# How the GpSimd engine starts each unit's running row sum in the forgetting-attention stage

A Trainium2 kernel in raw Bass, reviewed for correctness before it was run.

## The reference

~~~python
import jax, jax.numpy as jnp
from jax import lax
import numpy as np
D_MODEL = 1024
BATCH = 1
SEQ = 2048
DEPTH = 1
EPS = 1e-6
HEAD_DIM = 64
LRU_WIDTH = 384
LRU_BLOCKS = 6
LRU_BLOCK = LRU_WIDTH // LRU_BLOCKS
CONV_WIDTH = 4
LRU_C = 8.0
FOX_HEADS = 6
FOX_WIDTH = FOX_HEADS * HEAD_DIM
Q_BLOCK = 128
GLA_HEADS = 4
GLA_DK = 64
GLA_DV = 64
GLA_KW = GLA_HEADS * GLA_DK
GLA_VW = GLA_HEADS * GLA_DV
GLA_RANK = 16
GLA_TAU = 16.0
GLA_CHUNK = 64
D_MIX = LRU_WIDTH + FOX_WIDTH + GLA_VW
SPLIT_SIZES = (LRU_WIDTH, LRU_WIDTH, FOX_WIDTH, FOX_WIDTH, FOX_WIDTH, FOX_HEADS,
               GLA_KW, GLA_KW, GLA_VW, GLA_RANK, GLA_VW)
D_IN = sum(SPLIT_SIZES)
D_FF = -(-8 * D_MODEL // (3 * 256)) * 256
N_MOD = 6
kernel_name = 'hybrid_rglru_fox_gla_block'
def rms_norm(x, gain):
    xf = x.astype(jnp.float32)
    y = xf * lax.rsqrt(jnp.mean(xf * xf, axis=-1, keepdims=True) + EPS)
    return (y * gain.astype(jnp.float32)).astype(x.dtype)
def causal_depthwise_conv(x, w, b):
    S = x.shape[1]
    K = w.shape[0]
    xp = jnp.pad(x, ((0, 0), (K - 1, 0), (0, 0)))
    out = xp[:, K - 1:K - 1 + S] * w[K - 1] + b
    for j in range(K - 1):
        out = out + xp[:, j:j + S] * w[j]
    return out
def rg_lru(x, w_r, b_r, w_i, b_i, lam):
    B, S, _ = x.shape
    xb = x.reshape(B, S, LRU_BLOCKS, LRU_BLOCK)
    r = jax.nn.sigmoid(jnp.einsum('bsnd,nde->bsne', xb, w_r).reshape(B, S, LRU_WIDTH) + b_r)
    i = jax.nn.sigmoid(jnp.einsum('bsnd,nde->bsne', xb, w_i).reshape(B, S, LRU_WIDTH) + b_i)
    log_a = (-LRU_C * r.astype(jnp.float32) * jax.nn.softplus(-lam.astype(jnp.float32)))
    a = jnp.exp(log_a)
    mult = jnp.sqrt(-jnp.expm1(2.0 * log_a))
    u = mult * (i * x).astype(jnp.float32)
    def combine(left, right):
        a1, b1 = left
        a2, b2 = right
        return a1 * a2, a2 * b1 + b2
    _, h = lax.associative_scan(combine, (a, u), axis=1)
    return h.astype(x.dtype)
def forgetting_attention(q, k, v, f_logit, b_f, q_gain, k_gain):
    B, S, _ = q.shape
    q = rms_norm(q.reshape(B, S, FOX_HEADS, HEAD_DIM), q_gain).transpose(0, 2, 1, 3)
    k = rms_norm(k.reshape(B, S, FOX_HEADS, HEAD_DIM), k_gain).transpose(0, 2, 1, 3)
    v = v.reshape(B, S, FOX_HEADS, HEAD_DIM).transpose(0, 2, 1, 3)
    log_f = jax.nn.log_sigmoid((f_logit + b_f).astype(jnp.float32))
    cum = jnp.cumsum(log_f, axis=1).transpose(0, 2, 1)
    scale = HEAD_DIM ** -0.5
    k_pos = jnp.arange(S)
    def one_block(start):
        qb = lax.dynamic_slice_in_dim(q, start, Q_BLOCK, axis=2)
        cb = lax.dynamic_slice_in_dim(cum, start, Q_BLOCK, axis=2)
        s = (jnp.einsum('bhqd,bhkd->bhqk', qb, k).astype(jnp.float32) * scale
             + cb[..., :, None] - cum[..., None, :])
        q_pos = start + jnp.arange(Q_BLOCK)
        s = jnp.where(k_pos[None, :] <= q_pos[:, None], s, -jnp.inf)
        p = jax.nn.softmax(s, axis=-1)
        return jnp.einsum('bhqk,bhkd->bhqd', p.astype(v.dtype), v)
    starts = jnp.arange(S // Q_BLOCK) * Q_BLOCK
    o = lax.map(one_block, starts)
    return o.transpose(1, 0, 3, 2, 4).reshape(B, S, FOX_WIDTH)
def gated_linear_attention(q, k, v, low, g, w_alpha, b_alpha, out_gain):
    B, S, _ = q.shape
    nc = S // GLA_CHUNK
    def to_chunks(t, d):
        return t.reshape(B, nc, GLA_CHUNK, GLA_HEADS, d).transpose(0, 3, 1, 2, 4).astype(jnp.float32)
    log_alpha = jax.nn.log_sigmoid((low @ w_alpha + b_alpha).astype(jnp.float32)) / GLA_TAU
    qh = to_chunks(q, GLA_DK) * (GLA_DK ** -0.5)
    kh = to_chunks(k, GLA_DK)
    vh = to_chunks(v, GLA_DV)
    la = to_chunks(log_alpha, GLA_DK)
    bcum = jnp.cumsum(la, axis=3)
    b_last = bcum[..., -1:, :]
    q_dec = qh * jnp.exp(bcum)
    k_dec = kh * jnp.exp(-bcum)
    k_to_end = kh * jnp.exp(b_last - bcum)
    att = jnp.einsum('bhnid,bhnjd->bhnij', q_dec, k_dec)
    att = jnp.where(jnp.tril(jnp.ones((GLA_CHUNK, GLA_CHUNK), dtype=bool)), att, 0.0)
    o_intra = jnp.einsum('bhnij,bhnjv->bhniv', att, vh)
    kv = jnp.einsum('bhnjd,bhnjv->bhndv', k_to_end, vh)
    decay = jnp.exp(b_last[..., 0, :])
    def step(state, inp):
        dec, kv_n = inp
        return dec[..., None] * state + kv_n, state
    init = jnp.zeros((B, GLA_HEADS, GLA_DK, GLA_DV), jnp.float32)
    _, s_prev = lax.scan(step, init, (decay.transpose(2, 0, 1, 3), kv.transpose(2, 0, 1, 3, 4)))
    s_prev = s_prev.transpose(1, 2, 0, 3, 4)
    o_inter = jnp.einsum('bhnid,bhndv->bhniv', q_dec, s_prev)
    o = (o_intra + o_inter).transpose(0, 2, 3, 1, 4).reshape(B, S, GLA_HEADS, GLA_DV)
    o = rms_norm(o, out_gain).reshape(B, S, GLA_VW)
    return (o * jax.nn.silu(g.astype(jnp.float32))).astype(q.dtype)
def hybrid_layer(x, c_act, norm1_gain, norm2_gain, w_mod, b_mod, w_in, conv_w, conv_b,
                 lru_w_r, lru_b_r, lru_w_i, lru_b_i, lru_lambda, fox_b_f, fox_q_gain,
                 fox_k_gain, gla_w_alpha, gla_b_alpha, gla_out_gain, w_out,
                 ffn_w_gate_up, ffn_w_down):
    mod = (c_act @ w_mod + b_mod)[:, None, :]
    shift1, scale1, gate1, shift2, scale2, gate2 = jnp.split(mod, N_MOD, axis=-1)
    h = rms_norm(x, norm1_gain) * (1.0 + scale1) + shift1
    proj = h @ w_in
    (xa, ya, fq, fk, fv, ff, gq, gk, gv, glow, gg) = jnp.split(
        proj, np.cumsum(SPLIT_SIZES)[:-1].tolist(), axis=-1)
    xa = causal_depthwise_conv(xa, conv_w, conv_b)
    out_a = rg_lru(xa, lru_w_r, lru_b_r, lru_w_i, lru_b_i, lru_lambda) * jax.nn.gelu(ya)
    out_b = forgetting_attention(fq, fk, fv, ff, fox_b_f, fox_q_gain, fox_k_gain)
    out_c = gated_linear_attention(gq, gk, gv, glow, gg, gla_w_alpha, gla_b_alpha, gla_out_gain)
    mix = jnp.concatenate([out_a, out_b, out_c], axis=-1) @ w_out
    x = x + gate1 * mix
    h = rms_norm(x, norm2_gain) * (1.0 + scale2) + shift2
    gt, up = jnp.split(h @ ffn_w_gate_up, 2, axis=-1)
    x = x + gate2 * ((jax.nn.silu(gt) * up) @ ffn_w_down)
    return x
def setup_inputs(seed: int = 0) -> dict:
    key = jax.random.key(seed)
    ks = jax.random.split(key, 24)
    f32 = jnp.float32
    L = DEPTH
    def nrm(k, shape, fan_in, mult=1.0):
        return (jax.random.normal(k, shape, f32) * (mult * fan_in ** -0.5)).astype(f32)
    def gain(k, shape):
        return 1.0 + 0.02 * jax.random.normal(k, shape, f32)
    def small(k, shape):
        return 0.01 * jax.random.normal(k, shape, f32)
    a0 = jax.random.uniform(ks[12], (L, LRU_WIDTH), f32, minval=0.9, maxval=0.999)
    return {
        'x': jax.random.normal(ks[0], (BATCH, SEQ, D_MODEL), f32),
        'c': jax.random.normal(ks[1], (BATCH, D_MODEL), f32),
        'norm1_gain': gain(ks[2], (L, D_MODEL)),
        'norm2_gain': gain(ks[3], (L, D_MODEL)),
        'w_mod': nrm(ks[4], (L, D_MODEL, N_MOD * D_MODEL), D_MODEL, 0.5),
        'b_mod': small(ks[5], (L, N_MOD * D_MODEL)),
        'w_in': nrm(ks[6], (L, D_MODEL, D_IN), D_MODEL),
        'conv_w': nrm(ks[7], (L, CONV_WIDTH, LRU_WIDTH), CONV_WIDTH),
        'conv_b': small(ks[8], (L, LRU_WIDTH)),
        'lru_w_r': nrm(ks[9], (L, LRU_BLOCKS, LRU_BLOCK, LRU_BLOCK), LRU_BLOCK),
        'lru_b_r': small(ks[10], (L, LRU_WIDTH)),
        'lru_w_i': nrm(ks[11], (L, LRU_BLOCKS, LRU_BLOCK, LRU_BLOCK), LRU_BLOCK),
        'lru_b_i': small(ks[13], (L, LRU_WIDTH)),
        'lru_lambda': jnp.log(a0) - jnp.log1p(-a0),
        'fox_b_f': jax.random.uniform(ks[14], (L, FOX_HEADS), f32, minval=1.0, maxval=4.0),
        'fox_q_gain': gain(ks[15], (L, HEAD_DIM)),
        'fox_k_gain': gain(ks[16], (L, HEAD_DIM)),
        'gla_w_alpha': nrm(ks[17], (L, GLA_RANK, GLA_KW), GLA_RANK),
        'gla_b_alpha': small(ks[18], (L, GLA_KW)),
        'gla_out_gain': gain(ks[19], (L, GLA_DV)),
        'w_out': nrm(ks[20], (L, D_MIX, D_MODEL), D_MIX),
        'ffn_w_gate_up': nrm(ks[21], (L, D_MODEL, 2 * D_FF), D_MODEL),
        'ffn_w_down': nrm(ks[22], (L, D_FF, D_MODEL), D_FF),
    }
def reference(x, c, norm1_gain, norm2_gain, w_mod, b_mod, w_in, conv_w, conv_b,
              lru_w_r, lru_b_r, lru_w_i, lru_b_i, lru_lambda, fox_b_f, fox_q_gain,
              fox_k_gain, gla_w_alpha, gla_b_alpha, gla_out_gain, w_out,
              ffn_w_gate_up, ffn_w_down):
    c_act = jax.nn.silu(c)
    for l in range(DEPTH):
        x = hybrid_layer(x, c_act, norm1_gain[l], norm2_gain[l], w_mod[l], b_mod[l], w_in[l],
                         conv_w[l], conv_b[l], lru_w_r[l], lru_b_r[l], lru_w_i[l], lru_b_i[l],
                         lru_lambda[l], fox_b_f[l], fox_q_gain[l], fox_k_gain[l],
                         gla_w_alpha[l], gla_b_alpha[l], gla_out_gain[l], w_out[l],
                         ffn_w_gate_up[l], ffn_w_down[l])
    return x
_drawn_inputs = setup_inputs
def setup_inputs(seed=0):
    import zlib
    import numpy as np
    out = dict(_drawn_inputs(seed))
    spreads = {}
    factors = {'norm1_gain': 8.0,
     'norm2_gain': 30.571,
     'b_mod': 4.809,
     'conv_b': 47.222,
     'lru_b_r': 58.62,
     'lru_b_i': 54.409,
     'fox_q_gain': 53.002,
     'fox_k_gain': 42.829,
     'gla_w_alpha': 2.673,
     'gla_b_alpha': 64.0,
     'gla_out_gain': 23.784,
     'fox_b_f': 3.896}
    for name, (base, spread) in spreads.items():
        noise = np.random.default_rng([zlib.crc32(name.encode()), seed]).standard_normal(out[name].shape)
        drawn = base * np.exp(spread * noise) if base else spread * noise
        out[name] = __import__('jax').numpy.asarray(drawn.astype(out[name].dtype))
    for name, factor in factors.items():
        out[name] = (out[name] * factor).astype(out[name].dtype)
    return out
~~~

## The kernel before

This version passed the check below.

Parts that the change does not touch are left out, as marked.

~~~python
from contextlib import ExitStack
import numpy as np
import concourse.bass as bass
from concourse import mybir
F32 = mybir.dt.float32
F32R = mybir.dt.float32r
U32 = mybir.dt.uint32
ALU = mybir.AluOpType
ACT = mybir.ActivationFunctionType
AX = mybir.AxisListType
P = 128
D_MODEL = 1024
SEQ = 2048
EPS = 1e-6
HEAD_DIM = 64
LRU_WIDTH = 384
CONV_WIDTH = 4
LRU_C = 8.0
FOX_HEADS = 6
GLA_HEADS = 4
GLA_RANK = 16
GLA_TAU = 16.0
GLA_CHUNK = 64
D_FF = 2816
KD = D_MODEL // P
KF = D_FF // P
BLK = 512
NBLK = SEQ // BLK
LRU_T = LRU_WIDTH // P
FOX_T = FOX_HEADS * HEAD_DIM // P
GLA_T = GLA_HEADS * HEAD_DIM // P
T_XA, T_YA = 0, LRU_T
T_FQ = T_YA + LRU_T
T_FK, T_FV = T_FQ + FOX_T, T_FQ + 2 * FOX_T
T_GQ = T_FV + FOX_T
T_GK, T_GV, T_GG = T_GQ + GLA_T, T_GQ + 2 * GLA_T, T_GQ + 3 * GLA_T
T_MISC = T_GG + GLA_T
N_PROJ = T_MISC + 1
FF_ROW = 32
MIX_T = LRU_T + FOX_T + GLA_T
MASKED = -1.0e30
C_MEAN, C_HEAD, C_IDENT, C_CAUSAL, C_CAUSAL_T, C_CHUNK = range(6)
VEC = {}
# ... lines 44 to 49 left out
N_VEC = _at
MOD_COLS = 256
MOD_CHUNKS = 6 * D_MODEL // MOD_COLS
# ... lines 53 to 57 left out
def project_in_and_recur(nc, vec, mod, xT, w_mod, w_in, w_gates, consts, vec_in, proj, mix):
    PAD = CONV_WIDTH - 1
    FIRST_CHUNKS = 2 * D_MODEL // MOD_COLS
    PAIRS = N_PROJ // 2
    LRU_PAIR = 5
    CHUNKS_A_PAIR = (MOD_CHUNKS - FIRST_CHUNKS) // (LRU_PAIR - 1)
    assert CHUNKS_A_PAIR == 4 and T_XA == 0 and 2 * LRU_PAIR > T_YA + LRU_T and LRU_PAIR + 2 * LRU_T < PAIRS
    SOFTPLUS, LINKS = 5, PAD - 1 + 6
    with ExitStack() as ctx:
        sb = lambda n, s, d=F32: ctx.enter_context(nc.sbuf_tensor(n, s, d))
        ps = lambda n, s, d=F32: ctx.enter_context(nc.psum_tensor(n, s, d))
        sems = []
        def sem(n):
            sems.append(ctx.enter_context(nc.semaphore(n)))
            return sems[-1]
        two = lambda n: [sem(n + "_even"), sem(n + "_odd")]
        with nc.sbuf_tensor("x_late", [P, KD, SEQ], F32) as x_late:
# ... lines 75 to 128 left out
        with nc.Block() as block:
# ... lines 130 to 271 left out
            def _(dve):
# ... lines 273 to 304 left out
                FIRST_COLS = SCALE1 + KD
                SUMS = (KD - 1) * FIRST_CHUNKS + 1
# ... lines 307 to 317 left out
                for n in range(NBLK):
# ... lines 319 to 322 left out
                    if n >= 2:
                        dve.wait_ge(h_ready, n - 1)
                    nc.vector.tensor_tensor(xb, x_src(n), rstd[:, None, :].to_broadcast([P, KD, BLK]), ALU.mult).then_inc(xn_ready, 1)
                    if n + 1 < NBLK:
                        sum_squares(n + 1)
# ... lines 328 to 433 left out
def fox_operands(nc, vec, consts, fox_rows, proj, q_split, k_split, bias_split, v_nat):
    HEADS2 = 2 * FOX_HEADS
    TILES = 2 * FOX_T
    HALF = SEQ // 2
    HALVES = [(t, w) for t in range(TILES) for w in range(2)]
    with ExitStack() as ctx:
        sb = lambda n, s, d=F32: ctx.enter_context(nc.sbuf_tensor(n, s, d))
        ps = lambda n, s, d=F32: ctx.enter_context(nc.psum_tensor(n, s, d))
        sem = lambda n: ctx.enter_context(nc.semaphore(n))
# ... lines 443 to 453 left out
        ones_col = sb("fp_ones_col", [FF_ROW + FOX_HEADS, 1])
        ones_row = ones_col[FF_ROW:FF_ROW + FOX_HEADS].to_broadcast([FOX_HEADS, SEQ])
        gains = sb("fp_gains", [P, 2])
        banks = ps("fp_banks", [P, 8, BLK])
# ... lines 458 to 512 left out
                act.wait_ge(f_out, 48)
                for u, (t, w) in enumerate(HALVES):
                    act.wait_ge(normed, u + 1)
                    if u >= 2:
                        act.wait_ge(lo_done, u - 1)
                        act.wait_ge(hi_out[u % 2], 32 * (u // 2))
                    nc.scalar.activation(hi[:, u % 2], qk[:, t, cols(w)], ACT.Copy).then_inc(hi_done, 1)
            @block.vector
            def _(dve):
                nc.vector.tensor_scalar(gains[:, 0:1], vec[:, VEC["q_gain"]:VEC["q_gain"] + 1], HEAD_DIM ** -0.5, None, ALU.mult)
                nc.vector.tensor_copy(gains[:, 1:2], vec[:, VEC["k_gain"]:VEC["k_gain"] + 1])
                dve.wait_ge(f_out, 16)
                nc.vector.tensor_scalar(logit, logit, vec[FF_ROW:FF_ROW + FOX_HEADS, VEC["b_f"]:VEC["b_f"] + 1], None, ALU.add).then_inc(f_link, 1)
                dve.wait_ge(ln_done, 2)
                nc.vector.tensor_scalar(err, e_neg, 1.0, None, ALU.add).then_inc(f_link, 1)
                dve.wait_ge(ln_done, 3)
                nc.vector.scalar_tensor_tensor(out=err, in0=err, scalar=-1.0, in1=e_neg, op0=ALU.add, op1=ALU.subtract).then_inc(f_link, 1)
                dve.wait_ge(f_link, 3)
                nc.vector.tensor_scalar(e_neg, logit, 0.0, None, ALU.min).then_inc(f_link, 1)
                nc.vector.tensor_tensor(log1p, log1p, err, ALU.subtract).then_inc(f_link, 1)
                dve.wait_ge(f_link, 5)
                nc.vector.tensor_tensor(err, log1p, e_neg, ALU.subtract).then_inc(f_link, 1)
                dve.wait_ge(f_link, 6)
                dve.wait_ge(f_act, 1)
                nc.vector.tensor_tensor_scan(log1p, ones_row, err, 0.0, ALU.mult, ALU.add).then_inc(f_link, 1)
                dve.wait_ge(f_link, 7)
                nc.vector.tensor_copy(bias_hi, log1p).then_inc(f_hi, 1)
                dve.wait_ge(f_hi, 1)
                nc.vector.tensor_tensor(bias_lo, log1p, bias_hi.bitcast(F32), ALU.subtract).then_inc(f_hi, 1)
                for n in range(4 * FOX_T):
                    j, g = n // 4, n % 4
                    dve.wait_ge(v_hi_done, n + 1)
                    for h in range(2):
                        last = nc.vector.tensor_tensor(v_lo[:, 2 * j + h, 4 * g:4 * g + 4],
                                                       banks[:, 4 + n % 4].rearrange("p (t h d) -> p t h d", t=4, h=2)[:, :, h],
                                                       v_hi[:, 2 * j + h, 4 * g:4 * g + 4].bitcast(F32), ALU.subtract)
                    last.then_inc(v_lo_done, 1)
                dve.wait_ge(summed, 2 * TILES)
                nc.vector.tensor_scalar(mean, banks[0:HEADS2, 0:4].rearrange("p b n -> p (b n)"), EPS, None, ALU.add).then_inc(chain, 1)
                dve.wait_ge(ln_done, 5)
                nc.vector.tensor_tensor(newton, rstd, rstd, ALU.mult).then_inc(chain, 1)
                dve.wait_ge(chain, 2)
                nc.vector.tensor_tensor(newton, newton, mean, ALU.mult).then_inc(chain, 1)
                dve.wait_ge(chain, 3)
                nc.vector.tensor_scalar(newton, newton, -0.5, 1.5, ALU.mult, ALU.add).then_inc(chain, 1)
                dve.wait_ge(chain, 4)
                nc.vector.tensor_tensor(rstd, rstd, newton, ALU.mult).then_inc(chain, 1)
                def norm(u):
                    t, w = HALVES[u]
                    dve.wait_ge(spread, u + 1)
                    nc.vector.scalar_tensor_tensor(out=qk[:, t, cols(w)], in0=qk[:, t, cols(w)], scalar=gains[:, t // FOX_T:t // FOX_T + 1],
                                                   in1=two_banks(w), op0=ALU.mult, op1=ALU.mult).then_inc(normed, 1)
                norm(0)
                dve.wait_ge(f_out, 48)
                for u, (t, w) in enumerate(HALVES):
                    if u + 1 < len(HALVES):
                        norm(u + 1)
                    dve.wait_ge(hi_done, u + 1)
                    if u >= 2:
                        dve.wait_ge(lo_out[u % 2], 32 * (u // 2))
                    nc.vector.tensor_tensor(lo[:, u % 2], qk[:, t, cols(w)], hi[:, u % 2].bitcast(F32), ALU.subtract).then_inc(lo_done, 1)
            @block.tensor
            def _(pe):
                pe.wait_ge(consts_in, 64)
                for n in range(4 * FOX_T):
                    if n >= 4:
                        pe.wait_ge(v_lo_done, n - 3)
                    for t in range(4):
                        o = (4 * (n % 4) + t) * P
                        last = nc.tensor.transpose(banks[:, 4 + n % 4, t * P:(t + 1) * P], v_raw[:, n // 4, o:o + P], ident[:])
                    last.then_inc(v_t, 1)
                for u, (t, w) in enumerate(HALVES):
                    pe.wait_ge(squared, u + 1)
                    for b in range(2):
                        last = nc.tensor.matmul(banks[0:HEADS2, 2 * w + b], rows_sel[:, t], squares[:, u % 2, b * BLK:(b + 1) * BLK], start=(t == 0), stop=(t == TILES - 1))
                    last.then_inc(summed, 1)
                pe.wait_ge(chain, 5)
                for u, (t, w) in enumerate(HALVES):
                    if u >= 2:
                        pe.wait_ge(normed, u - 1)
                    for b in range(2):
                        last = nc.tensor.matmul(banks[:, 2 * w + b], back_sel[:, t], rstd[:, (2 * w + b) * BLK:(2 * w + b + 1) * BLK], start=True, stop=True)
                    last.then_inc(spread, 1)
def forgetting_attention(nc, consts, q_split, k_split, bias_split, v_nat, mix):
    HPB = 2
    LOOPS = FOX_HEADS // HPB
    NU = HPB * NBLK
    UNITS = [(u // NBLK % HPB, u % NBLK) for u in range(2 * NU)]
    TPB = BLK // P
    VW = 2 * HEAD_DIM
    ITEMS = [(u, kt, max(0, kt - TPB * b)) for u, (hh, b) in enumerate(UNITS[:NU]) for kt in range(TPB * (b + 1))]
    CHUNKS = [(u, i, c, min(BLK, (TPB * b + i + 1) * P - c * BLK)) for u, (hh, b) in enumerate(UNITS) for i in range(TPB) for c in range(b + 1)]
    NC = NI = len(ITEMS)
    chunks_of = lambda u: [n for n, x in enumerate(CHUNKS) if x[0] == u]
    items_of = lambda u: [m for m, x in enumerate(ITEMS) if x[0] == u]
    LEAD, AHEAD = 22, 3
    turns = {m: [u for u in range(2 * NU) if chunks_of(u)[-1] - LEAD + 2 == m] for m in range(NI)}
    EARLY = [u for u in range(2 * NU) if chunks_of(u)[-1] - LEAD + 2 < 0]
    SB, TB, PB = 2, 2, 4
    on_pool = lambda m: ITEMS[m][1] % 3 == 1
    pool_count = lambda m: sum(on_pool(x) for x in range(m + 1))
    dve_count = lambda m: m + 1 - pool_count(m)
    POOL_ALL, DVE_ALL = pool_count(NI - 1), dve_count(NI - 1)
    with ExitStack() as ctx:
        sb = lambda n, s, d=F32: ctx.enter_context(nc.sbuf_tensor(n, s, d))
        ps = lambda n, s, d=F32: ctx.enter_context(nc.psum_tensor(n, s, d))
        sem = lambda n: ctx.enter_context(nc.semaphore(n))
        two = lambda n: [sem(n + "_even"), sem(n + "_odd")]
        k_a, q_a = sb("fa_k_a", [P, HPB, SEQ], F32R), sb("fa_q_a", [P, HPB, SEQ], F32R)
        v = sb("fa_v", [P, HPB, SEQ // P, VW], F32R)
        acc, ones = sb("fa_acc", [P, 2, BLK]), sb("fa_ones", [P, HEAD_DIM])
        k_b, q_b = sb("fa_k_b", [HEAD_DIM + 4, HPB, SEQ], F32R), sb("fa_q_b", [HEAD_DIM + 4, HPB, SEQ], F32R)
        MAXROW = HEAD_DIM + 2
        ROWS_B = HEAD_DIM + 4
        ident, ident_r = sb("fa_ident", [P, P]), sb("fa_ident_r", [P, P], F32R)
        masks, masks_r = sb("fa_masks", [P, 2, P]), sb("fa_masks_r", [P, 2, P], F32R)
        ch_max = sb("fa_ch_max", [P, 2, TPB, NBLK])
        neg_max = sb("fa_neg_max", [P, 2, TPB])
        m_cols = sb("fa_m_cols", [P, 2, TPB, ROWS_B], F32R)
        probs = sb("fa_probs", [P, PB, BLK])
        p_hi, p_lo = sb("fa_p_hi", [P, PB, BLK], F32R), sb("fa_p_lo", [P, PB, BLK], F32R)
        inv_sum, newton = sb("fa_inv_sum", [HEAD_DIM, 2, BLK]), sb("fa_newton", [HEAD_DIM, 2, BLK])
        o_t = sb("fa_o_t", [P, NBLK, BLK])
        s_ps, st_ps = ps("fa_s_ps", [P, SB, BLK]), ps("fa_st_ps", [P, TB, BLK])
        o_ps, m_ps, sum_ps = ps("fa_o_ps", [P, 2, BLK]), ps("fa_m_ps", [P, BLK]), ps("fa_sum_ps", [P, BLK])
        acc_done, sum_done, added = sem("fa_acc_done"), sem("fa_sum_done"), sem("fa_added")
        const_in, made, filled = sem("fa_const_in"), sem("fa_made"), sem("fa_filled")
        qk_in, v_ready = two("fa_qk_in"), sem("fa_v_ready")
        m_turned, m_copied = sem("fa_m_turned"), sem("fa_m_copied")
        s_done, max_done, neg_done, m_ready = sem("fa_s_done"), sem("fa_max_done"), sem("fa_neg_done"), sem("fa_m_ready")
        st_done, hi_done, lo_dve, lo_pool, pv_done = sem("fa_st_done"), sem("fa_hi_done"), sem("fa_lo_dve"), sem("fa_lo_pool"), sem("fa_pv_done")
        ln_sum, inv_done, corrected, fin_done, stored = sem("fa_ln_sum"), sem("fa_inv_done"), sem("fa_corrected"), sem("fa_fin_done"), [sem("fa_stored_block%d" % b) for b in range(NBLK)]
        with nc.Block() as block:
            @block.sync
            def _(sp):
                sp.dma_start(ident[:], consts[:, C_IDENT * P:(C_IDENT + 1) * P]).then_inc(const_in, 16)
                sp.dma_start(masks[:], consts[:, C_CAUSAL * P:(C_CAUSAL + 2) * P].rearrange("p (w n) -> p w n", w=2)).then_inc(const_in, 16)
                with sp.Fori(0, LOOPS) as j:
                    for hh in range(HPB):
                        h = bass.ds(HPB * j + hh, 1)
                        sp.wait_ge(st_done, NI * j + (items_of(NBLK * hh + NBLK - 1)[-1] + 1))
                        one = lambda t: t.rearrange("o d n -> (o d) n")
                        sp.dma_start(q_a[:, hh].bitcast(F32), q_split[h].rearrange("o w d n -> (o w d) n")).then_inc(qk_in[hh], 16)
                        sp.dma_start(k_a[0:HEAD_DIM, hh].bitcast(F32), one(k_split[h, 0])).then_inc(qk_in[hh], 16)
                        sp.dma_start(k_a[HEAD_DIM:P, hh].bitcast(F32), one(k_split[h, 0])).then_inc(qk_in[hh], 16)
                        sp.dma_start(q_b[0:HEAD_DIM, hh].bitcast(F32), one(q_split[h, 0])).then_inc(qk_in[hh], 16)
                        sp.dma_start(k_b[0:HEAD_DIM, hh].bitcast(F32), one(k_split[h, 1])).then_inc(qk_in[hh], 16)
                        sp.wait_ge(filled, 2)
                        sp.dma_start(k_b[HEAD_DIM:MAXROW, hh].bitcast(F32), one(bias_split[h])).then_inc(qk_in[hh], 16)
                sp.sem_inc(qk_in[0], 96)
            @block.gpsimd
            def _(pool):
                nc.gpsimd.memset(q_b[HEAD_DIM:].bitcast(F32), 1.0).then_inc(filled, 1)
                pool.wait_ge(filled, 1)
                nc.gpsimd.memset(k_b[HEAD_DIM:].bitcast(F32), 1.0).then_inc(filled, 1)
                pool.wait_ge(filled, 2)
                nc.gpsimd.memset(m_cols[:].bitcast(F32), 1.0).then_inc(filled, 1)
                pool.wait_ge(filled, 3)
                nc.gpsimd.memset(ones[:], 1.0).then_inc(filled, 1)
                pool.wait_ge(filled, 4)
                pool.sem_inc(acc_done, PB)
                def place_v(hh, head, used):
                    pool.wait_ge(pv_done, used)
                    src = v_nat[:, head].rearrange("p o t n -> p (o t) n")
                    nc.gpsimd.tensor_copy(v[:, hh], src.bitcast(F32)).then_inc(v_ready, 1)
                def row_sum(m, base, units):
                    u, kt, r = ITEMS[m]
                    pool.wait_ge(hi_done, base + (m + 1))
                    if kt == 0:
                        pool.wait_ge(sum_done, units + (u + 1))
                        nc.gpsimd.tensor_copy(acc[:, u % 2], probs[:, m % PB]).then_inc(acc_done, 1)
                    else:
                        pool.wait_ge(acc_done, base + (m + PB))
                        nc.gpsimd.tensor_tensor(acc[:, u % 2, r * P:BLK], acc[:, u % 2, r * P:BLK], probs[:, m % PB, r * P:BLK], ALU.add).then_inc(acc_done, 1)
                def lows(base, units, head):
                    for m, (u, kt, r) in enumerate(ITEMS):
                        if m == 3:
                            place_v(1, head(1), base + NI)
                        if m == NI // 2 + 4 and head(2) is not None:
                            place_v(0, head(2), base + (NI + NI // 2))
                        if on_pool(m):
                            pool.wait_ge(hi_done, base + (m + 1))
                            nc.gpsimd.tensor_tensor(p_lo[:, m % PB, r * P:BLK], probs[:, m % PB, r * P:BLK], p_hi[:, m % PB, r * P:BLK].bitcast(F32),
                                                    ALU.subtract).then_inc(lo_pool, 1)
                        row_sum(m, base, units)
                place_v(0, slice(0, 1), NI)
                with pool.Fori(0, LOOPS - 1) as j:
                    lows(NI * j, NU * j, lambda h: bass.ds(HPB * j + h, 1))
                last = FOX_HEADS - HPB
                lows(NI * (LOOPS - 1), NU * (LOOPS - 1), lambda h: slice(last + h, last + h + 1) if h < HPB else None)
            @block.scalar
            def _(act):
                act.sem_inc(m_copied, 1)
                act.wait_ge(filled, 4)
                for b in range(NBLK):
                    act.sem_inc(stored[b], 16)
                def copy_m(u, loops):
                    hh, b = UNITS[u]
                    act.wait_ge(m_turned, loops + (u + 3))
                    nc.scalar.activation(q_b[HEAD_DIM:ROWS_B, hh, b * BLK:(b + 1) * BLK], m_ps[HEAD_DIM:ROWS_B], ACT.Copy).then_inc(m_copied, 1)
                for u in EARLY:
                    copy_m(u, 0)
                with act.Fori(0, LOOPS) as j:
                    def store(b):
                        act.wait_ge(fin_done, NU * j + (NBLK + b + 3))
                        act.dma_start(mix[bass.ds(j + LRU_T, 1), :, b * BLK:(b + 1) * BLK].rearrange("o p n -> (o p) n"), o_t[:, b]).then_inc(stored[b], 16)
                    def invert(u):
                        act.wait_ge(sum_done, NU * j + (u + 3))
                        act.wait_ge(fin_done, NU * j + (u + 1))
                        nc.scalar.activation(newton[:, u % 2], sum_ps[0:HEAD_DIM], ACT.Ln).then_inc(ln_sum, 1)
                        act.wait_ge(ln_sum, NU * j + (u + 1))
                        nc.scalar.activation(inv_sum[:, u % 2], newton[:, u % 2], ACT.Exp, scale=-1.0).then_inc(inv_done, 1)
                    for m, (u, kt, r) in enumerate(ITEMS):
                        cols = slice(r * P, BLK)
                        act.wait_ge(st_done, NI * j + (NI + m + 1))
                        act.wait_ge(pv_done, NI * j + (NI + m + 1 - PB))
                        act.wait_ge(acc_done, NI * j + (m + 1))
                        nc.scalar.activation(probs[:, m % PB, cols], st_ps[:, m % TB, cols], ACT.Exp)
                        nc.scalar.activation(p_hi[:, m % PB, cols], st_ps[:, m % TB, cols], ACT.Exp).then_inc(hi_done, 1)
                        for x in turns.get(m - 1, ()):
                            copy_m(x, NU * j)
                        if u > 0 and kt == 3:
                            invert(u - 1)
                        if u > NBLK and kt == 7:
                            store(u - NBLK - 1)
                    invert(NU - 1)
                    store(NBLK - 1)
                for b in range(NBLK):
                    act.wait_ge(stored[b], 16 + 16 * LOOPS)
            @block.vector
            def _(dve):
                dve.wait_ge(const_in, 32)
                nc.vector.tensor_copy(ident_r[:], ident[:]).then_inc(made, 1)
                nc.vector.tensor_copy(masks_r[:], masks[:]).then_inc(made, 1)
                dve.sem_inc(max_done, SB)
                dve.sem_inc(fin_done, 2)
                dve.sem_inc(pv_done, NI)
                dve.sem_inc(m_turned, 2)
                dve.wait_ge(filled, 3)
                def maxima(n, chunks, units):
                    u, i, c, w = CHUNKS[n]
                    b = UNITS[u][1]
                    dve.wait_ge(s_done, chunks + (n + 1))
                    nc.vector.tensor_reduce(ch_max[:, u % 2, i, c:c + 1], s_ps[:, n % SB, 0:w], AX.X, ALU.max).then_inc(max_done, 1)
                    if n == chunks_of(u)[-1]:
                        dve.wait_ge(max_done, chunks + (n + 1 + SB))
                        nc.vector.tensor_reduce(neg_max[:, u % 2], ch_max[:, u % 2, :, 0:b + 1], AX.X, ALU.max, negate=True).then_inc(neg_done, 1)
                        dve.wait_ge(neg_done, 2 * units + (2 * u + 1))
                        dve.wait_ge(m_turned, units + (u + 1))
                        nc.vector.tensor_copy(m_cols[:, u % 2, :, MAXROW], neg_max[:, u % 2]).then_inc(neg_done, 1)
                        dve.wait_ge(neg_done, 2 * units + (2 * u + 2))
                        nc.vector.tensor_tensor(m_cols[:, u % 2, :, MAXROW + 1], neg_max[:, u % 2], m_cols[:, u % 2, :, MAXROW].bitcast(F32), ALU.subtract).then_inc(m_ready, 1)
                for n in range(LEAD):
                    maxima(n, 0, 0)
                with dve.Fori(0, LOOPS) as j:
                    def correct(u):
                        dve.wait_ge(inv_done, NU * j + (u + 1))
                        nc.vector.tensor_tensor(newton[:, u % 2], sum_ps[0:HEAD_DIM], inv_sum[:, u % 2], ALU.mult).then_inc(corrected, 1)
                    def finish(u):
                        hh, b = UNITS[u]
                        dve.wait_ge(corrected, 3 * NU * j + (3 * u + 1))
                        nc.vector.scalar_tensor_tensor(out=inv_sum[:, u % 2], in0=newton[:, u % 2], scalar=-2.0, in1=inv_sum[:, u % 2], op0=ALU.add, op1=ALU.mult).then_inc(corrected, 1)
                        dve.wait_ge(pv_done, NI * j + (NI + items_of(u)[-1] + 1))
                        dve.wait_ge(corrected, 3 * NU * j + (3 * u + 2))
                        nc.vector.tensor_copy(newton[:, u % 2], o_ps[HEAD_DIM:P, u % 2]).then_inc(corrected, 1)
                        dve.wait_ge(corrected, 3 * NU * j + (3 * u + 3))
                        nc.vector.tensor_tensor(newton[:, u % 2], newton[:, u % 2], o_ps[0:HEAD_DIM, u % 2], ALU.add).then_inc(added, 1)
                        dve.wait_ge(added, NU * j + (u + 1))
                        if hh == 0:
                            dve.wait_ge(stored[b], 16 * j + 16)
                        nc.vector.scalar_tensor_tensor(out=o_t[HEAD_DIM * hh:HEAD_DIM * (hh + 1), b], in0=newton[:, u % 2], scalar=-1.0, in1=inv_sum[:, u % 2], op0=ALU.mult, op1=ALU.mult).then_inc(fin_done, 1)
                    for m, (u, kt, r) in enumerate(ITEMS):
                        if not on_pool(m):
                            dve.wait_ge(hi_done, NI * j + (m + 1))
                            nc.vector.tensor_tensor(p_lo[:, m % PB, r * P:BLK], probs[:, m % PB, r * P:BLK], p_hi[:, m % PB, r * P:BLK].bitcast(F32),
                                                    ALU.subtract).then_inc(lo_dve, 1)
                        maxima(m + LEAD, NC * j, NU * j)
                        if u > 0 and kt == 2:
                            correct(u - 1)
                        if u > 0 and kt == 3:
                            finish(u - 1)
                    correct(NU - 1)
                    finish(NU - 1)
            @block.tensor
            def _(pe):
                pe.wait_ge(made, 2)
                pe.wait_ge(filled, 2)
                pe.sem_inc(st_done, NI)
                pe.sem_inc(sum_done, 2)
                def score(n, loop):
                    u, i, c, w = CHUNKS[n]
                    hh, b = UNITS[u]
                    if n == chunks_of(u)[0] and b == 0:
                        pe.wait_ge(qk_in[hh], 96 * loop + (96 * (u // NU) + 96))
                    pe.wait_ge(max_done, NC * loop + (n + 1))
                    out, keys = s_ps[:, n % SB, 0:w], slice(c * BLK, c * BLK + w)
                    qt = slice((TPB * b + i) * P, (TPB * b + i + 1) * P)
                    diagonal = c == b
                    nc.tensor.matmul(out, q_a[:, hh, qt], k_a[:, hh, keys], start=True, stop=False)
                    last = nc.tensor.matmul(out, q_b[0:MAXROW, hh, qt], k_b[0:MAXROW, hh, keys], start=False, stop=not diagonal)
                    if diagonal:
                        last = nc.tensor.matmul(s_ps[:, n % SB, w - P:w], ident_r[:], masks_r[:, 0], start=False, stop=True)
                    last.then_inc(s_done, 1)
                def turn_m(u, loop):
                    pe.wait_ge(m_ready, NU * loop + (u + 1))
                    pe.wait_ge(m_copied, NU * loop + (u + 1))
                    for i in range(TPB):
                        last = nc.tensor.matmul(m_ps[0:ROWS_B, i * P:(i + 1) * P], m_cols[:, u % 2, i], ident_r[:], start=True, stop=True)
                    last.then_inc(m_turned, 1)
                for n in range(LEAD):
                    score(n, 0)
                for u in EARLY:
                    turn_m(u, 0)
                with pe.Fori(0, LOOPS) as j:
                    def score_t(m):
                        u, kt, r = ITEMS[m]
                        hh, b = UNITS[u]
                        if m == items_of(u)[0]:
                            pe.wait_ge(m_copied, NU * j + (u + 2))
                        if m >= TB:
                            pe.wait_ge(hi_done, NI * j + (m + 1 - TB))
                        out, kts = st_ps[:, m % TB, r * P:BLK], slice(kt * P, (kt + 1) * P)
                        qs = slice(b * BLK + r * P, (b + 1) * BLK)
                        diagonal = kt >= TPB * b
                        nc.tensor.matmul(out, k_a[:, hh, kts], q_a[:, hh, qs], start=True, stop=False)
                        last = nc.tensor.matmul(out, k_b[:, hh, kts], q_b[:, hh, qs], start=False, stop=not diagonal)
                        if diagonal:
                            last = nc.tensor.matmul(st_ps[:, m % TB, r * P:(r + 1) * P], ident_r[:], masks_r[:, 1], start=False, stop=True)
                        last.then_inc(st_done, 1)
                    def times_v(m):
                        u, kt, r = ITEMS[m]
                        hh, b = UNITS[u]
                        if kt == 0:
                            pe.wait_ge(fin_done, NU * j + (u + 1))
                        if kt == 0 and b == 0:
                            pe.wait_ge(v_ready, HPB * j + (hh + 1))
                        if on_pool(m):
                            pe.wait_ge(lo_pool, POOL_ALL * j + pool_count(m))
                        else:
                            pe.wait_ge(lo_dve, DVE_ALL * j + dve_count(m))
                        qs, first, end = slice(r * P, BLK), kt == 0, kt == TPB * b + TPB - 1
                        nc.tensor.matmul(o_ps[:, u % 2, qs], v[:, hh, kt], p_hi[:, m % PB, qs], start=first, stop=False, skip_group_check=True)
                        nc.tensor.matmul(o_ps[:, u % 2, qs], v[:, hh, kt], p_lo[:, m % PB, qs], start=False, stop=end, skip_group_check=True).then_inc(pv_done, 1)
                    def row_sums(u):
                        pe.wait_ge(acc_done, NI * j + (items_of(u)[-1] + 1 + PB))
                        pe.wait_ge(corrected, 3 * NU * j + 3 * u)
                        nc.tensor.matmul(sum_ps[0:HEAD_DIM], ones[:], acc[:, u % 2], start=True, stop=True).then_inc(sum_done, 1)
                    for m in range(AHEAD):
                        score_t(m)
# ... lines 862 to 871 left out
def gated_linear_attention(nc, vec, consts, w_alpha, proj, mix):
    NCHUNK = SEQ // GLA_CHUNK
    GRP = 4
    NG = NBLK
    ALL = GLA_T * NG
    GPS = NG // 2
    span = lambda x: (x // 2, slice(x % 2 * SEQ // 2, (x % 2 + 1) * SEQ // 2))
    span_chunks = lambda x: slice(x % 2 * NCHUNK // 2, (x % 2 + 1) * NCHUNK // 2)
    CPG = BLK // GLA_CHUNK
    with ExitStack() as ctx:
        sb = lambda n, s, d=F32: ctx.enter_context(nc.sbuf_tensor(n, s, d))
        ps = lambda n, s, d=F32: ctx.enter_context(nc.psum_tensor(n, s, d))
        sem = lambda n: ctx.enter_context(nc.semaphore(n))
# ... lines 885 to 909 left out
        with nc.Block() as block:
# ... lines 911 to 998 left out
            def _(dve):
# ... lines 1000 to 1008 left out
                def cumulate(x):
# ... lines 1010 to 1018 left out
                    dve.wait_ge(cumulated, 5 * x + 4)
                    nc.vector.tensor_tensor(chunks(one_e[:, at]), chunks(b_cum[:, at])[:, :, GLA_CHUNK - 1:GLA_CHUNK].to_broadcast([P, NCHUNK // 2, GLA_CHUNK]),
                                            chunks(b_cum[:, at]), ALU.subtract).then_inc(cumulated, 1)
                def decayed(x):
# ... lines 1023 to 1033 left out
                def mask_att(n):
                    for h in range(2):
                        dve.wait_ge(att_done, 2 * n + h + 1)
                        if h == 0 and n >= 2:
                            dve.wait_ge(o_done, n - 1)
                        nc.vector.copy_predicated(att[:, n % 2, h], mask[:, None, :].to_broadcast([P, GRP, P]).bitcast(U32),
                                                  att_ps[:, h].rearrange("p (t n) -> p t n", t=GRP)).then_inc(att_masked, 1)
                def states(n):
# ... lines 1042 to 1153 left out
def project_out(nc, vec, mod, rms_all, xT, w_out, consts, mix, x2):
    with ExitStack() as ctx:
        sb = lambda n, s, d=F32: ctx.enter_context(nc.sbuf_tensor(n, s, d))
        ps = lambda n, s, d=F32: ctx.enter_context(nc.psum_tensor(n, s, d))
        sem = lambda n: ctx.enter_context(nc.semaphore(n))
# ... lines 1159 to 1274 left out
def feed_forward(nc, vec, mod, rms_all, w_gate_up, w_down, x2, yT):
    UP, DOWN = KF, 2 * KD
    UNITS = UP + DOWN
    HALF = KF // 2
    KHALVES = range(0, KD // 2), range(KD // 2, KD)
    with ExitStack() as ctx:
        sb = lambda n, s, d=F32: ctx.enter_context(nc.sbuf_tensor(n, s, d))
        ps = lambda n, s, d=F32: ctx.enter_context(nc.psum_tensor(n, s, d))
        sem = lambda n: ctx.enter_context(nc.semaphore(n))
# ... lines 1284 to 1301 left out
        with nc.Block() as block:
# ... lines 1303 to 1397 left out
            def _(dve):
# ... lines 1399 to 1402 left out
                def scale(t):
# ... lines 1404 to 1407 left out
                    for ks in KHALVES:
                        at = slice(ks[0], ks[-1] + 1)
                        nc.vector.tensor_tensor(x_blk[:, at], x_blk[:, at], rstd[:, None, :].to_broadcast([P, len(ks), BLK]), ALU.mult).then_inc(xn_ready, 1)
                def norm(t):
                    for w, ks in enumerate(KHALVES):
# ... lines 1413 to 1527 left out
def build(nc, xT, vec_in, w_mod, w_in, w_gates, w_alpha, w_out, w_gate_up, w_down, consts, fox_rows, yT):
    proj = nc.dram_tensor("proj_dram", [N_PROJ, P, SEQ], F32).ap()
    xT = xT.rearrange("k p n -> p k n")
    with ExitStack() as ctx:
        vec = ctx.enter_context(nc.sbuf_tensor("vec", [P, N_VEC], F32))
        mod = ctx.enter_context(nc.sbuf_tensor("mod", [P, 6 * KD], F32))
        mix = nc.dram_tensor("mix_dram", [MIX_T, P, SEQ], F32).ap()
        project_in_and_recur(nc, vec, mod, xT, w_mod, w_in, w_gates, consts, vec_in, proj, mix)
        x2 = nc.dram_tensor("x2_dram", [KD, P, SEQ], F32).ap()
        q_split = nc.dram_tensor("q_split_dram", [FOX_HEADS, 2, HEAD_DIM, SEQ], F32).ap()
        k_split = nc.dram_tensor("k_split_dram", [FOX_HEADS, 2, HEAD_DIM, SEQ], F32).ap()
        bias_split = nc.dram_tensor("bias_split_dram", [FOX_HEADS, 2, SEQ], F32).ap()
        with nc.sbuf_tensor("v_nat", [P, FOX_HEADS, SEQ // P, 2 * HEAD_DIM], F32R) as v_nat:
# ... lines 1541 to 1543 left out
        rms_all = ctx.enter_context(nc.sbuf_tensor("rms_all", [P, SEQ], F32))
        project_out(nc, vec, mod, rms_all, xT, w_out, consts, mix, x2)
        feed_forward(nc, vec, mod, rms_all, w_gate_up, w_down, x2, yT)
def kernel(**inputs):
# ... lines 1548 to 1551 left out
    args = [nc.dram_tensor(f"in_{name}", a.shape, mybir.dt.from_np(a.dtype), kind="ExternalInput").ap() for name, a in arrays.items()]
    args.append(nc.dram_tensor("out_yT", (KD, P, SEQ), F32, kind="ExternalOutput").ap())
# ... lines 1554 to 1558 left out
~~~

## The change

In forgetting attention the GpSimd engine keeps a running sum of probability tiles in `acc`, one of two buffers per unit, and TensorE later contracts it with `ones` to get the softmax denominators. The first key tile of a unit has to overwrite `acc` rather than add to it. This version writes that first tile as an elementwise product of `probs` with a broadcast column of `ones`, so the whole chain of row sums uses `tensor_tensor`. The result is the same copy of `probs`, and all waits and increments stay as they were.

~~~diff
--- before.py
+++ after.py
@@ -679,9 +679,9 @@
                     u, kt, r = ITEMS[m]
                     pool.wait_ge(hi_done, base + (m + 1))
                     if kt == 0:
                         pool.wait_ge(sum_done, units + (u + 1))
-                        nc.gpsimd.tensor_copy(acc[:, u % 2], probs[:, m % PB]).then_inc(acc_done, 1)
+                        nc.gpsimd.tensor_tensor(acc[:, u % 2], probs[:, m % PB], ones[:, 0:1].to_broadcast([P, BLK]), ALU.mult).then_inc(acc_done, 1)
                     else:
                         pool.wait_ge(acc_done, base + (m + PB))
                         nc.gpsimd.tensor_tensor(acc[:, u % 2, r * P:BLK], acc[:, u % 2, r * P:BLK], probs[:, m % PB, r * P:BLK], ALU.add).then_inc(acc_done, 1)
                 def lows(base, units, head):
~~~

## The check

The check is the build for the chip, then a run in the instruction-level simulator with its race detector on. The run must end, and the outputs must be finite and agree with the reference within bounds. The ways it can end:

A. it passes
B. a data race: two accesses to the same memory (SBUF, PSUM or DRAM) that nothing orders, a PSUM bank conflict among them
C. a semaphore race: a wait that different increments can meet, or an increment or clear that is not ordered with a wait and can change what the wait sees
D. deadlock or hang: instructions wait on each other for ever, whether the build finds the cycle, the simulator stops, or the run times out
E. NaN or inf turns up in an output or on the way
F. wrong values: finite, but they differ from the reference by more than the check allows
G. a read of memory that was never written or still holds another tile's data, or an access out of bounds
H. the build refuses the kernel: no space, an operand or instruction that the hardware rules do not allow, or a check of the builder such as low-precision accumulation
I. the chip stops the program with an error

## The review, before the run

The change replaces one instruction with another on the same engine. It has the same output, the same first input and the same `.then_inc(acc_done, 1)`. The only new access is a read of `ones[:, 0:1]`, so that was checked first.

**`ones`, the new operand.** It is `sb("fa_ones", [P, HEAD_DIM])`, float32. Its only writer is `nc.gpsimd.memset(ones[:], 1.0).then_inc(filled, 1)`, the fourth increment of `filled`. `pool.wait_ge(filled, 4)` follows before any `row_sum`, outside the `Fori`, so it covers both loop trips and the unrolled last one. This wait matters because the Trainium skill's "GPSIMD Engine Reference" says consecutive Pool instructions do not order the cores; here a semaphore does. Nothing writes `ones` afterwards. TensorE also reads it in `row_sums`, but two reads do not conflict.

**Shapes and access pattern.** `ones[:, 0:1]` is [128, 1], and `to_broadcast([P, BLK])` gives a zero step over 512 columns. `ones_row` uses the same form on a [6, 1] slice as a scan operand. `rstd[:, None, :].to_broadcast(...)` feeds a `tensor_tensor`. `acc[:, u % 2]` and `probs[:, m % PB]` are both [128, 512]. All three operands are float32 in SBUF, start at partition 0 and are aligned. No PSUM operand reaches GpSimd. The engine already runs `tensor_tensor` with add and subtract; multiply is an ordinary ALU operation.

**`probs` read.** At `kt == 0`, `r = max(0, kt - TPB * b)` is 0, so ScalarE's `Exp` has written all 512 columns. `pool.wait_ge(hi_done, base + (m + 1))` waits for the second `Exp` on ScalarE's in-order queue, as before. Reuse is guarded by `act.wait_ge(acc_done, NI * j + (m + 1))`. With the initial 4 (`PB`), reaching m+1 needs items through m−4 finished, which is exactly the previous user of that slot.

**`acc` reuse.** The wait is `sum_done >= units + u + 1`, with 2 pre-counted by TensorE. It therefore needs u−1 row sums complete in the loop, that is units 0 to u−2, the last reader of `acc[:, u % 2]`. The next add waits for `acc_done >= base + m + PB`, that is item m−1 complete. If m−1 is the new multiply, its write has landed.

**Counts.** A unit of block b has 4(b+1) items: 4+8+12+16 = 40 per head, so NI = 80 and NU = 8. Each item still increments `acc_done` once, for 80 a trip and 244 after three trips including the initial 4. `row_sums(u)` waits for `items_of(u)[-1] + 1 + PB`, which the last add of the unit reaches. `lo_pool`, `v_ready` and `sum_done` are untouched. No cycle is added, since the multiply waits for nothing new at run time.

**Timing.** The "GPSIMD Engine Reference" puts a two-input operation at about 2.6 cycles per element against roughly line rate for one input. The multiply may hold GpSimd longer and contend with VectorE for the shared read port. That costs time only, because every consumer of a delayed GpSimd result waits on `acc_done`, `lo_pool` or `v_ready` rather than on elapsed time.

**Numerics.** Multiplying float32 by 1.0 gives back the value. Masked entries are 0 and stay 0. A flushed subnormal would not matter to a denominator that receives the row-maximum term. The multiply cannot create an infinity or NaN that the copy would not have carried.

**Space.** There is no new buffer, bank or semaphore.

The place that deserves the least trust is the broadcast second operand on a GpSimd `tensor_tensor`: the visible code shows that form only on VectorE. A zero element step is an ordinary access pattern, and nothing in the rules restricts it on GpSimd.

Chances: A 95%, B 1%, C 0.5%, D 0.5%, E 0.5%, F 0.5%, G 0.5%, H 1%, I 0.5%.

Forecast: A.

## The result

The version passed the check. It also gave the right result on a Trainium2 chip.

## An earlier try

An earlier version of this change was refused by the build:

~~~text
AssertionError: tensor_tensor on nc.gpsimd: max with in0 dt.float32, in1 dt.float32 and out dt.float32 has no Pool-engine datapath: with a floating-point out the Pool engine runs only pow, or add, subtract and mult on floating-point inputs (neuron-cc: NCC_IBIR766 "the Pool engine only supports pow/add/subtract/mult for float TensorTensor", or NCC_IXCG966 / NCC_IXCG083 when in0 is a 32- or 64-bit integer); use nc.vector.tensor_tensor
  line 663, in forgetting_attention: @block.gpsimd
  line 700, in _: lows(NI * j, NU * j, lambda h: bass.ds(HPB * j + h, 1))
  line 697, in lows: row_sum(m, base, units)
  line 683, in row_sum: nc.gpsimd.tensor_tensor(acc[:, u % 2], probs[:, m % PB], probs[:, m % PB], ALU.max).then_inc(acc_done, 1)
~~~

From that version to this one:

~~~diff
--- before.py
+++ after.py
@@ -674,19 +674,19 @@
                 def place_v(hh, head, used):
                     pool.wait_ge(pv_done, used)
                     src = v_nat[:, head].rearrange("p o t n -> p (o t) n")
                     nc.gpsimd.tensor_copy(v[:, hh], src.bitcast(F32)).then_inc(v_ready, 1)
                 def row_sum(m, base, units):
                     u, kt, r = ITEMS[m]
                     pool.wait_ge(hi_done, base + (m + 1))
                     if kt == 0:
                         pool.wait_ge(sum_done, units + (u + 1))
-                        nc.gpsimd.tensor_tensor(acc[:, u % 2], probs[:, m % PB], probs[:, m % PB], ALU.max).then_inc(acc_done, 1)
+                        nc.gpsimd.tensor_tensor(acc[:, u % 2], probs[:, m % PB], ones[:, 0:1].to_broadcast([P, BLK]), ALU.mult).then_inc(acc_done, 1)
                     else:
                         pool.wait_ge(acc_done, base + (m + PB))
                         nc.gpsimd.tensor_tensor(acc[:, u % 2, r * P:BLK], acc[:, u % 2, r * P:BLK], probs[:, m % PB, r * P:BLK], ALU.add).then_inc(acc_done, 1)
                 def lows(base, units, head):
                     for m, (u, kt, r) in enumerate(ITEMS):
                         if m == 3:
                             place_v(1, head(1), base + NI)
                         if m == NI // 2 + 4 and head(2) is not None:
                             place_v(0, head(2), base + (NI + NI // 2))
~~~

## Why

The version passed the check and gave the right result on the chip.

**The operation on GpSimd.** The edited line asks the Pool engine for a float32 `tensor_tensor` with `ALU.mult`. The earlier try used `ALU.max` with `probs[:, m % PB]` as both inputs, which gives the same values as a copy. The build refused it: "with a floating-point out the Pool engine runs only pow, or add, subtract and mult on floating-point inputs". `mult` is on that list. The printed lines that were already there use only `ALU.add` and `ALU.subtract` in a `tensor_tensor` on this engine, so they do not show that `mult` is allowed; the message and the passing build do. The second input changed between the two tries as well, from a full tile to a zero-step broadcast. The passing build shows that the broadcast is accepted.

**The new input.** `nc.gpsimd.memset(ones[:], 1.0).then_inc(filled, 1)` is the only writer of `ones`, and its increment is the fourth of `filled`. `pool.wait_ge(filled, 4)` stands before the loop. A second path leads to the same order: ScalarE passes `act.wait_ge(filled, 4)` before its first `Exp`, and each row sum waits on `hi_done`. A column that was not filled in time would scale `acc` by bytes that the memset had not yet written. With the Pool wait removed, the `hi_done` path would still stand; whether the race detector would accept that was not run.

**Reuse of `acc`.** The line `pool.wait_ge(sum_done, units + (u + 1))` precedes the overwrite. TensorE pre-counts 2, so u − 1 row sums of the trip must have finished, units 0 to u − 2. Unit u − 2 is the last one that used the same half of `acc`. A threshold lower by one would no longer cover the `matmul` that reads `acc` for unit u − 2. A second path would still order it: ScalarE passes the `sum_done` wait in that earlier unit's `invert` before the first `Exp` of unit u, and the row sum waits on that `Exp` through `hi_done`. The lower threshold was not run.

**The chain inside a unit.** The add at item m waits for `base + (m + PB)`. With 4 pre-counted, that is m items finished, so item m − 1 has written `acc`. The edited line keeps `.then_inc(acc_done, 1)`. In code order the multiply of item 0 stands before the add of item 1, both on GpSimd. Without the increment on the multiply, the first trip's add of item 1 would wait for 5 with only 4 counted, and the only other instructions that raise `acc_done` after the start are the adds, of which this is the first: a hang, not run.

**Reuse of `probs`.** `act.wait_ge(acc_done, NI * j + (m + 1))` needs the items up to m − 4 finished. Item m − 4 is the last one that used that slot of four.

**Values.** At `kt == 0` the offset r is 0, so `Exp` has written all 512 columns and the multiply covers all of `acc[:, u % 2]`. Multiplying by 1.0 keeps each float32 value. The check is a comparison within bounds; bit equality with the old copy was not shown.

The evidence gives no timing for either version. It does not tell whether the two-input form slows GpSimd or VectorE.

## On a chip

The version was run on a Trainium2 chip and its result was right, so the numbers are settled for that run. The Trainium skill's "GPSIMD Engine Reference" warns that consecutive Pool instructions are not a barrier between cores; here, by the code, the multiply reads and writes the same partitions as the memset and the adds, and semaphores order them as well. The cost of the two-input form on the chip is not shown.

## The review in hindsight

The forecast was right. The steps that decided it were the `filled` order for `ones`, the `acc_done` and `sum_done` counts with their initial 4 and 2, and the full 512-column coverage at `kt == 0`.

One flaw is real. The review wrote "multiply is an ordinary ALU operation" and moved on. That was assumed: the printed GpSimd `tensor_tensor` lines show only add and subtract, and the refusal of `ALU.max` shows that this engine takes a short list of operations for floating-point output. Multiply is on the list, so the conclusion survived, but the same sentence would have let `max` through. The review gave its least trust to the broadcast operand, while the operation itself was the place where the neighbouring version failed.

A smaller point: it tied the `filled` wait to the rule about Pool cores. That rule concerns partitions written by a different core, and the memset and the multiply use the same partitions on the same cores. The wait still supplies the order; the reason given was not the fitting one.

## What to carry to other kernels

When an elementwise instruction on GpSimd gets a new operation, check that operation against what the engine runs for the input and output dtypes; for a `tensor_tensor` with floating-point inputs and output the build's message allows only pow, add, subtract and mult. Two forms that give equal values, such as max(x, x) and x times 1.0, can differ in whether they build. When an instruction is swapped in place, check that its increment is still there and that every new operand has a writer ordered before it.
